# A change to a kernel

A Trainium2 kernel in raw Bass for eight cores. Each change is traced through the code before it is run; then its result is given, and at the end why.

## The reference

~~~python
import math
import jax, jax.numpy as jnp
from jax import lax
import numpy as np
D_MODEL = 1024
BATCH = 16
SEQ = 2048
DEPTH = 2
CHUNK = 64
N_MIXERS = 2
N_A = (DEPTH + 1) // 2
N_B = DEPTH // 2
CONV_W = 3
CONV_GROUPS = 16
HG_EXPAND = 128
HG_HEADS = D_MODEL // HG_EXPAND
HG_DV = D_MODEL // HG_HEADS
MEM_LEN = 256
X_HEADS = 4
X_HEAD_DIM = D_MODEL // X_HEADS
D_FF = ((8 * D_MODEL // 3 + 255) // 256) * 256
EPS = 1e-6
kernel_name = "hybrid_shortconv_hgrn2_memxattn"
def rmsnorm(x, g):
    xf = x.astype(jnp.float32)
    y = xf * lax.rsqrt(jnp.mean(xf * xf, axis=-1, keepdims=True) + EPS)
    return (y * g.astype(jnp.float32)).astype(x.dtype)
def short_conv_mixer(h, w_in, w_conv, w_out):
    s = h.shape[1]
    gb, gc, u = jnp.split(h @ w_in, 3, axis=-1)
    u = gc * u
    up = jnp.pad(u, ((0, 0), (CONV_W - 1, 0), (0, 0)))
    z = sum(w_conv[j] * up[:, j:j + s] for j in range(CONV_W))
    return (gb * z) @ w_out
def _gla_chunk_step(state, inp):
    q, k, v, logg = inp
    c = q.shape[2]
    b = jnp.cumsum(logg, axis=2)
    o_inter = jnp.einsum('bhtk,bhkv->bhtv', q * jnp.exp(b), state)
    tri = jnp.tril(jnp.ones((c, c), dtype=bool))
    dec = jnp.where(tri[None, None, :, :, None],
                    b[:, :, :, None, :] - b[:, :, None, :, :], -jnp.inf)
    attn = jnp.einsum('bhtk,bhsk,bhtsk->bhts', q, k, jnp.exp(dec))
    o_intra = jnp.einsum('bhts,bhsv->bhtv', attn, v)
    b_last = b[:, :, -1:, :]
    new_state = (jnp.exp(b_last[:, :, 0, :])[..., None] * state
                 + jnp.einsum('bhsk,bhsv->bhkv', k * jnp.exp(b_last - b), v))
    return new_state, o_inter + o_intra
def hgrn2_mixer(h, w_in, w_out, g_norm, lb):
    bsz, s, _ = h.shape
    q, f, i, og = jnp.split(h @ w_in, 4, axis=-1)
    q = jax.nn.silu(q.astype(jnp.float32))
    lbf = lb.astype(jnp.float32)
    g = lbf + (1.0 - lbf) * jax.nn.sigmoid(f.astype(jnp.float32))
    k = 1.0 - g
    logg = jnp.log(g)
    nc = s // CHUNK
    def to_chunks(t, d):
        return t.astype(jnp.float32).reshape(bsz, nc, CHUNK, HG_HEADS, d).transpose(1, 0, 3, 2, 4)
    xs = (to_chunks(q, HG_EXPAND), to_chunks(k, HG_EXPAND), to_chunks(i, HG_DV), to_chunks(logg, HG_EXPAND))
    s0 = jnp.zeros((bsz, HG_HEADS, HG_EXPAND, HG_DV), jnp.float32)
    _, o = lax.scan(_gla_chunk_step, s0, xs)
    o = o.transpose(1, 0, 3, 2, 4).reshape(bsz, s, HG_HEADS, HG_DV)
    o = rmsnorm(o, g_norm.reshape(HG_HEADS, HG_DV))
    o = o.reshape(bsz, s, D_MODEL).astype(h.dtype) * jax.nn.silu(og)
    return o @ w_out
def memory_cross_attn(h, mem_n, w_q, w_kv, w_o):
    bsz, s, _ = h.shape
    q = (h @ w_q).reshape(bsz, s, X_HEADS, X_HEAD_DIM)
    k, v = jnp.split(mem_n @ w_kv, 2, axis=-1)
    k = k.reshape(bsz, -1, X_HEADS, X_HEAD_DIM)
    v = v.reshape(bsz, -1, X_HEADS, X_HEAD_DIM)
    sc = jnp.einsum('bshd,bmhd->bhsm', q.astype(jnp.float32), k.astype(jnp.float32)) * (X_HEAD_DIM ** -0.5)
    p = jax.nn.softmax(sc, axis=-1).astype(h.dtype)
    o = jnp.einsum('bhsm,bmhd->bshd', p, v).reshape(bsz, s, D_MODEL)
    return o @ w_o
def swiglu(h, w_in, w_out):
    a, b = jnp.split(h @ w_in, 2, axis=-1)
    return (jax.nn.silu(a) * b) @ w_out
def setup_inputs(seed: int = 0) -> dict:
    key = jax.random.key(seed)
    ks = jax.random.split(key, 24)
    d = D_MODEL
    def w(k, shape, fan_in):
        return jax.random.normal(k, shape, jnp.float32) * fan_in ** -0.5
    def gain(k, shape):
        return 1.0 + 0.02 * jax.random.normal(k, shape, jnp.float32)
    return {
        "x": jax.random.normal(ks[0], (BATCH, SEQ, d), jnp.float32),
        "mem": jax.random.normal(ks[1], (BATCH, MEM_LEN, d), jnp.float32),
        "norm_mix": gain(ks[2], (DEPTH, d)),
        "conv_w_in": w(ks[3], (N_A, d, 3 * d), d),
        "conv_w": w(ks[4], (N_A, CONV_W, d), CONV_W),
        "conv_w_out": w(ks[5], (N_A, d, d), d),
        "hgrn_w_in": w(ks[6], (N_B, d, 4 * d), d),
        "hgrn_w_out": w(ks[7], (N_B, d, d), d),
        "hgrn_norm": gain(ks[8], (N_B, d)),
        "hgrn_lb": 0.5 * jax.random.normal(ks[9], (DEPTH, d), jnp.float32),
        "norm_xattn": gain(ks[10], (DEPTH, d)),
        "norm_mem": gain(ks[11], (DEPTH, d)),
        "xattn_w_q": w(ks[12], (DEPTH, d, d), d),
        "xattn_w_kv": w(ks[13], (DEPTH, d, 2 * d), d),
        "xattn_w_o": w(ks[14], (DEPTH, d, d), d),
        "norm_ffn": gain(ks[15], (DEPTH, d)),
        "ffn_w_in": w(ks[16], (DEPTH, d, 2 * D_FF), d),
        "ffn_w_out": w(ks[17], (DEPTH, D_FF, d), D_FF),
        "final_norm": gain(ks[18], (d,)),
    }
def reference(x, mem, norm_mix, conv_w_in, conv_w, conv_w_out, hgrn_w_in, hgrn_w_out, hgrn_norm, hgrn_lb,
              norm_xattn, norm_mem, xattn_w_q, xattn_w_kv, xattn_w_o, norm_ffn, ffn_w_in, ffn_w_out, final_norm):
    lb_all = jnp.cumsum(jax.nn.softmax(hgrn_lb.astype(jnp.float32), axis=0), axis=0)
    lb_all = lb_all - lb_all[0:1]
    for i in range(DEPTH):
        h = rmsnorm(x, norm_mix[i])
        if i % N_MIXERS == 0:
            j = i // N_MIXERS
            y = short_conv_mixer(h, conv_w_in[j], conv_w[j], conv_w_out[j])
        else:
            j = i // N_MIXERS
            y = hgrn2_mixer(h, hgrn_w_in[j], hgrn_w_out[j], hgrn_norm[j], lb_all[i])
        x = x + y
        h = rmsnorm(x, norm_xattn[i])
        x = x + memory_cross_attn(h, rmsnorm(mem, norm_mem[i]), xattn_w_q[i], xattn_w_kv[i], xattn_w_o[i])
        h = rmsnorm(x, norm_ffn[i])
        x = x + swiglu(h, ffn_w_in[i], ffn_w_out[i])
    return rmsnorm(x, final_norm)
~~~

## The kernel

This version passes the check below. Parts that the changes do not touch are left out, as marked.

~~~python
import numpy as np
from contextlib import ExitStack
import concourse.bass as bass
import concourse.mybir as mybir
from concourse.bass_utils import run_bass_kernel_spmd
F32 = mybir.dt.float32
BF16 = mybir.dt.bfloat16
ALU = mybir.AluOpType
AF = mybir.ActivationFunctionType
D = 1024
DFF = 2816
MEM = 256
EPS = 1e-6
NSLOT = 4
EPOCH = 4096
ENGINES = ("pe", "act", "dve", "pool", "sp")
class Op:
    __slots__ = ("eng", "fn", "reads", "writes", "dma", "idx", "waits", "signal", "count", "semkey")
    def __init__(self, eng, fn, reads, writes, dma):
        self.eng = eng
        self.fn = fn
        self.reads = tuple(reads)
        self.writes = tuple(writes)
        self.dma = dma
        self.waits = {}
        self.signal = False
        self.count = 0
        self.semkey = None
class Prog:
    def __init__(self):
        self.ops = []
    def add(self, eng, fn, reads=(), writes=(), dma=None):
        op = Op(eng, fn, reads, writes, dma)
        op.idx = len(self.ops)
        self.ops.append(op)
        return op
    def pe(self, fn, reads=(), writes=()):
        return self.add("pe", fn, reads, writes)
    def act(self, fn, reads=(), writes=()):
        return self.add("act", fn, reads, writes)
    def dve(self, fn, reads=(), writes=()):
        return self.add("dve", fn, reads, writes)
    def pool(self, fn, reads=(), writes=()):
        return self.add("pool", fn, reads, writes)
    def dma(self, q, stream, fn, reads=(), writes=()):
        return self.add(q, fn, reads, writes, dma=stream)
    def analyze(self, force_signal=()):
# ... lines 48 to 50 left out
        for op in self.ops:
# ... lines 52 to 64 left out
            for d in deps:
                a = self.ops[d]
                if a.dma is not None:
                    nd.append(d)
                    continue
                if op.dma is None and a.eng == op.eng and a.eng == "pe":
                    continue
                if d > best.get(a.eng, -1):
# ... lines 73 to 87 left out
        for op in self.ops:
            if not op.signal:
                continue
            if op.dma is not None:
                key = ("dma", op.dma)
                cnt[key] = cnt.get(key, 0) + 16
                op.count = cnt[key]
            else:
                r = raw.get(op.eng, 0)
                key = ("eng", op.eng, r // EPOCH)
# ... lines 98 to 119 left out
    def emit(self, sems, block, final_waits=()):
        per = {e: [o for o in self.ops if o.eng == e] for e in ENGINES}
        def run(name):
            def body(eng):
                for op in per[name]:
                    for k, v in op.waits.items():
                        eng.wait_ge(sems[k], v)
                    ins = op.fn(eng)
                    if op.signal:
                        ins.then_inc(sems[op.semkey], 16 if op.dma is not None else 1)
                if name == "sp":
                    for k, v in final_waits:
                        eng.wait_ge(sems[k], v)
            return body
# ... lines 134 to 138 left out
FFN_GROUPS = ((0, 8), (8, 8), (16, 6))
def layer_pieces(l):
    out = []
    if l % 2 == 0:
# ... lines 143 to 146 left out
        for p in range(2):
            out.append(("out", ("conv", p, 8), [("conv_w_out", j, 0, 8, p * 512, 512, 0)]))
    else:
        j = l // 2
        for p in range(4):
# ... lines 152 to 175 left out
def all_pieces():
    res = []
    for l in range(2):
        res.append(layer_pieces(l))
    return res
# ... lines 181 to 195 left out
def _fm(v):
    return np.asarray(v, np.float32).reshape(8, 128).T
CST_COLS = {}
def pack_consts(inputs):
    cols = []
    off = [0]
    def put(name, arr):
        CST_COLS[name] = (off[0], arr.shape[1])
        off[0] += arr.shape[1]
        cols.append(arr)
# ... lines 206 to 211 left out
    put("gn", _fm(inputs["hgrn_norm"][0]))
    for jj in range(3):
        put("cw%d" % jj, _fm(inputs["conv_w"][0][jj]))
    for jj in range(2):
        put("lb%d" % jj, _fm(inputs["hgrn_lb"][jj]))
    return np.ascontiguousarray(np.concatenate(cols, axis=1))
def const_tables():
    s = np.arange(128)
    tri = (s[:, None] <= s[None, :]).astype(np.float32)
    ident = np.eye(128, dtype=np.float32)
    return np.ascontiguousarray(np.concatenate([ident, tri], axis=1))
def build_program(S, NSEQ, nsub=6, final=True):
    NT = S // 512
    NL = S // 128
# ... lines 226 to 232 left out
    xd = nc.dram_tensor("xT", [NSEQ, D, S], F32, kind="ExternalInput").ap()
    md = nc.dram_tensor("memT", [NSEQ, D, MEM], F32, kind="ExternalInput").ap()
    wpd = nc.dram_tensor("wp", [npieces, 128, 8 * 512], F32, kind="ExternalInput").ap()
    cstd = nc.dram_tensor("cst", [128, ncst], F32, kind="ExternalInput").ap()
    ctabd = nc.dram_tensor("ctab", [128, 256], F32, kind="ExternalInput").ap()
    od = nc.dram_tensor("outT", [NSEQ, D, S], F32, kind="ExternalOutput").ap()
    P = Prog()
    es = ExitStack()
    sb = lambda name, shape, dt: es.enter_context(nc.sbuf_tensor(name, shape, dt))
    xT = sb("xT_sb", [128, 8, S], F32)
    hT = sb("hT_sb", [128, 8, S], BF16)
    aT = sb("aT_sb", [128, 8, S], BF16)
    slots = [sb("slot%d" % i, [128, 8, 512], BF16) for i in range(NSLOT)]
    NF, NB = 11, 12
    big = sb("F_sb", [128, NF, 512], F32)
# ... lines 248 to 275 left out
    psb = [es.enter_context(nc.psum_tensor("ps%d" % i, [128, 512], F32)) for i in range(8)]
    ps_state = {"n": 0}
    ps_state["ring"] = list(range(8))
    def nps():
        r = ps_state["ring"]
        b = r[ps_state["n"] % len(r)]
        ps_state["n"] += 1
        return b
    def cc(name, c=None):
        o, n = CST_COLS[name]
        if c is None:
            return cst[:, o:o + n]
        return cst[:, o + c:o + c + 1]
    P.dma("sp", "cst0", lambda e: e.dma_start(out=cst[:], in_=cstd), writes=["cst"])
    P.dma("sp", "cst1", lambda e: e.dma_start(out=ctab, in_=ctabd), writes=[("F", 10)])
    P.dve(lambda e: e.tensor_copy(out=identb[:], in_=ctab[:, 0:128]), reads=[("F", 10)], writes=["identb"])
    P.dve(lambda e: e.tensor_copy(out=maskb[:], in_=ctab[:, 128:256]), reads=[("F", 10)], writes=["maskb"])
# ... lines 293 to 303 left out
    def xtok(c, tt):
        return ("x", c, tt)
    def htok(tt):
        return ("h", tt)
    def atok(c, tt):
        return ("a", c, tt)
    def norm_squares(src_fn, N, reads, btmps, cs):
        for c in cs:
            bi = btmps[c % len(btmps)]
            P.act(lambda e, c=c, bi=bi: e.activation(out=Bp[bi][:, 0:N], in_=src_fn(c), func=AF.Square),
                  reads=[reads(c)], writes=[("B", bi)])
    def norm_sums(pb, N, btmps, cs):
        for c in cs:
            bi = btmps[c % len(btmps)]
            P.pe(lambda e, c=c, bi=bi: e.matmul(psb[pb][:, 0:N], lhsT=onesb[:], rhs=Bp[bi][:, 0:N],
                                                start=(c == 0), stop=(c == 7)),
                 reads=[("B", bi), "onesb"], writes=[("ps", pb)])
    def norm_root(N, ftmp, pb):
        P.act(lambda e: e.activation(out=Fp[ftmp][:, 0:N], in_=psb[pb][:, 0:N], func=AF.Ln,
                                     bias=EPS, scale=1.0 / D),
              reads=[("ps", pb)], writes=[("F", ftmp)])
        P.act(lambda e: e.activation(out=Fp[ftmp][:, 0:N], in_=Fp[ftmp][:, 0:N], func=AF.Exp, scale=-0.5),
              reads=[("F", ftmp)], writes=[("F", ftmp)])
    def norm_apply(src_fn, g_name, N, reads, out_fn, out_writes, ftmp, cs):
        for c in cs:
            P.dve(lambda e, c=c: e.scalar_tensor_tensor(out=out_fn(c), in0=src_fn(c), scalar=cc(g_name, c),
                                                        in1=Fp[ftmp][:, 0:N], op0=ALU.mult, op1=ALU.mult),
                  reads=[reads(c), ("F", ftmp), "cst"], writes=[out_writes(c)])
    def norm_scale(src_fn, g_name, N, reads, out_fn, out_writes, ftmp, pb):
        norm_root(N, ftmp, pb)
        norm_apply(src_fn, g_name, N, reads, out_fn, out_writes, ftmp, range(8))
    def norm_tile(src_fn, g_name, N, reads, out_fn, out_writes, ftmp, btmps):
        pb = nps()
        n = len(btmps)
        for c0 in range(0, 8, n):
            cs = range(c0, min(8, c0 + n))
            norm_squares(src_fn, N, reads, btmps, cs)
            norm_sums(pb, N, btmps, cs)
        norm_scale(src_fn, g_name, N, reads, out_fn, out_writes, ftmp, pb)
    pending = []
    def flush():
        while pending:
            pending.pop(0)()
    def norm_late(src_fn, g_name, N, reads, out_fn, out_writes, ftmp, after=None):
        btmps = list(range(8))
        norm_squares(src_fn, N, reads, btmps, range(8))
        def rest():
            pb = nps()
            norm_sums(pb, N, btmps, range(8))
            norm_scale(src_fn, g_name, N, reads, out_fn, out_writes, ftmp, pb)
            if after is not None:
                after()
        pending.append(rest)
    def out_stage(slot, stok, info, after_tile=None):
        _, p, nkc = info
        for tt in range(NT):
            ts = slice(tt * 512, (tt + 1) * 512)
            for mo in range(4):
                pb = nps()
                ca = p * 4 + mo
                for kc in range(nkc):
                    P.pe(lambda e, kc=kc, mo=mo, pb=pb, ts=ts: e.matmul(
                        psb[pb][:], lhsT=slot[:, kc, mo * 128:(mo + 1) * 128], rhs=aT[:, kc, ts],
                        start=(kc == 0), stop=(kc == nkc - 1)),
                        reads=[stok, atok(kc, tt)], writes=[("ps", pb)])
                P.dve(lambda e, ca=ca, pb=pb, ts=ts: e.tensor_tensor(out=xT[:, ca, ts], in0=psb[pb][:],
                                                                     in1=xT[:, ca, ts], op=ALU.add),
                      reads=[("ps", pb), xtok(ca, tt)], writes=[xtok(ca, tt)])
            if after_tile is not None:
                after_tile(tt)
    def norm_args(g_name, tt):
        ts = slice(tt * 512, (tt + 1) * 512)
        return (lambda c: xT[:, c, ts], g_name, 512, lambda c: xtok(c, tt), lambda c: hT[:, c, ts], lambda c: htok(tt))
    def norm_one(g_name, tt, late=None):
        args = norm_args(g_name, tt)
        if late is None:
            norm_tile(*args, ftmp=9 + tt % 2, btmps=list(range(8)))
        else:
            norm_late(*args, ftmp=late)
    def lagged(g_name, late):
        def hook(tt):
            if tt >= 1:
                norm_one(g_name, tt - 1)
            if tt == NT - 1:
                norm_one(g_name, tt, late)
        return hook
    vstate = {"n": 0}
    def conv_in(slot, stok, m, tts):
        for tt in tts:
            ts = slice(tt * 512, (tt + 1) * 512)
# ... lines 394 to 396 left out
            if tt == 0:
                P.pool(lambda e, vb=vb: e.memset(vb[:, 0:2], 0.0), writes=[vtk])
            else:
                P.pool(lambda e, vb=vb: e.tensor_copy(out=vb[:, 0:2], in_=car[:, m, :]), reads=[("car", m)], writes=[vtk])
            pbs = []
            for sec in range(3):
                pb = nps()
                pbs.append(pb)
                for kc in range(8):
                    P.pe(lambda e, kc=kc, sec=sec, pb=pb, ts=ts: e.matmul(
                        psb[pb][:], lhsT=slot[:, kc, sec * 128:(sec + 1) * 128], rhs=hT[:, kc, ts],
                        start=(kc == 0), stop=(kc == 7)),
                        reads=[stok, htok(tt)], writes=[("ps", pb)])
            pgb, pgc, pu = pbs
            fu, fz = 2 + (tt % 2), 4 + (tt % 2)
# ... lines 412 to 419 left out
            P.act(lambda e, vb=vb, fz=fz, m=m: e.activation(out=Fp[fz], in_=vb[:, 2:514], func=AF.Copy,
                                                            scale=cc("cw2", m)),
                  reads=[vtk, "cst"], writes=[("F", fz)])
            P.dve(lambda e, vb=vb, fz=fz, m=m: e.scalar_tensor_tensor(out=Fp[fz], in0=vb[:, 1:513],
# ... lines 424 to 430 left out
            P.dve(lambda e, pgb=pgb, fz=fz, m=m, ts=ts: e.tensor_tensor(out=aT[:, m, ts], in0=psb[pgb][:],
                                                                        in1=Fp[fz], op=ALU.mult),
                  reads=[("ps", pgb), ("F", fz)], writes=[atok(m, tt)])
    def conv_stage(take, free, after):
        held = [take() for _ in range(4)]
        k = 0
        for tts in ((0, 1), (2,), (3,)):
            for m in range(4):
                for tt in tts:
                    conv_in(*held[m], m, (tt,))
                    if k in after:
                        after[k]()
                    k += 1
                if tts == (3,):
                    free()
        for m in range(4, 8):
            conv_in(*take(), m, range(NT))
            free()
    def ffn_in(slot, stok, lc0):
        for tt in range(NT):
            if tt == 1:
                flush()
            ts = slice(tt * 512, (tt + 1) * 512)
            for l2 in range(2):
                pa, pbk = nps(), nps()
                for (pb, co) in ((pa, l2 * 128), (pbk, 256 + l2 * 128)):
                    for kc in range(8):
                        P.pe(lambda e, kc=kc, pb=pb, co=co, ts=ts: e.matmul(
                            psb[pb][:], lhsT=slot[:, kc, co:co + 128], rhs=hT[:, kc, ts],
                            start=(kc == 0), stop=(kc == 7)),
                            reads=[stok, htok(tt)], writes=[("ps", pb)])
                fs = 6 + ((2 * tt + l2) % 2)
                lc = lc0 + l2
# ... lines 464 to 468 left out
    def bfview(ap, n):
        return ap.rearrange("p a b -> p (a b)").bitcast(BF16).rearrange("p (c t) -> p c t", c=n)
    memf = big[:, 0:4, :].rearrange("p a (b t) -> p (a b) t", b=2)
    memn = bfview(big[:, 4:6, :], 8)
    kT = bfview(big[:, 6:8, :], 8)
    vT = bsm[:, 8:12, :].rearrange("p a (b t) -> p (a b) t", b=2)
    Mh = aT[:, 0:4, :].rearrange("p a (b t) -> p (a b) t", b=2)
    VW = aT[:, 4:8, :].rearrange("p a (b t) -> p (a b) t", b=2)
    PT = [bfview(big[:, 4 * i:4 * i + 4, :], 8) for i in range(2)]
    PT_tok = [[("F", 4 * i + j) for j in range(4)] for i in range(2)]
    Ex = [big[:, 8:10, :].rearrange("p a b -> p (a b)"),
          gqk[:, 0:2, :].rearrange("p a b -> p (a b)")[:, 0:2048].bitcast(F32)]
    Ex_tok = [[("F", 8), ("F", 9)], [("gq", 0), ("gq", 1)]]
    Pn = [gqk[:, 2 + i, 0:1024] for i in range(2)]
    def m_tok(c):
        return [atok(c // 2, 2 * (c % 2)), atok(c // 2, 2 * (c % 2) + 1)]
    def w_tok(j):
        return m_tok(8 + j)
    def xa_mem(seq):
        mv = md[seq].rearrange("(c p) t -> p c t", p=128)
        P.dma("sp", "mem", lambda e: e.dma_start(out=memf, in_=mv), writes=[("F", i) for i in range(4)])
    def xa_memnorm(l):
        norm_tile(lambda c: memf[:, c, :], "g_mem%d" % l, MEM, lambda c: ("F", c // 2),
                  lambda c: memn[:, c, :], lambda c: ("F", 4 + c // 4), ftmp=8, btmps=[8, 9, 10, 11])
    def copy_out(k, out, src, scale, reads, writes):
        if k % 2 == 0:
            P.act(lambda e: e.activation(out=out, in_=src, func=AF.Copy, scale=scale), reads=reads, writes=writes)
        elif scale == 1.0:
            P.dve(lambda e: e.tensor_copy(out=out, in_=src), reads=reads, writes=writes)
        else:
            P.dve(lambda e: e.tensor_scalar(out=out, in0=src, scalar1=scale, scalar2=None, op0=ALU.mult),
                  reads=reads, writes=writes)
    def xa_chan(slot, stok, p, dst, dtok, scale):
        for jj in range(2):
            pb = nps()
            for k2 in range(2):
                j = jj * 2 + k2
                for kc in range(8):
                    P.pe(lambda e, kc=kc, j=j, k2=k2, pb=pb: e.matmul(
                        psb[pb][:, k2 * 256:(k2 + 1) * 256], lhsT=slot[:, kc, j * 128:(j + 1) * 128], rhs=memn[:, kc, :],
                        start=(kc == 0 and k2 == 0), stop=(kc == 7 and k2 == 1)),
                        reads=[stok, ("F", 4), ("F", 5)], writes=[("ps", pb)])
            d0 = p * 4 + jj * 2
            copy_out(jj, dst[:, d0:d0 + 2, :].rearrange("p a b -> p (a b)"), psb[pb][:], scale, [("ps", pb)], dtok(d0))
    def xa_fold(slot, stok, p):
        for cq in range(4):
            c = p * 4 + cq
            for hp in range(2):
                pb = nps()
                for h2 in range(2):
                    h = hp * 2 + h2
                    for dd in range(2):
                        P.pe(lambda e, h=h, h2=h2, dd=dd, pb=pb, cq=cq: e.matmul(
                            psb[pb][:, h2 * 256:(h2 + 1) * 256], lhsT=slot[:, 2 * h + dd, cq * 128:(cq + 1) * 128],
                            rhs=kT[:, 2 * h + dd, :], start=(h2 == 0 and dd == 0), stop=(h2 == 1 and dd == 1)),
                            reads=[stok, ("F", 6), ("F", 7)], writes=[("ps", pb)])
                copy_out(hp, Mh[:, c, hp * 512:(hp + 1) * 512], psb[pb][:], 1.0, [("ps", pb)], m_tok(c))
    def xa_vw(slot, stok, p):
        for j in range(8):
            h, mc = j // 2, j % 2
            pb = nps()
            for dd in range(2):
                P.pe(lambda e, dd=dd, pb=pb, h=h, mc=mc: e.matmul(
                    psb[pb][:], lhsT=vT[:, 2 * h + dd, mc * 128:(mc + 1) * 128], rhs=slot[:, 2 * h + dd, :],
                    start=(dd == 0), stop=(dd == 1)),
                    reads=[stok, ("B", 8 + h)], writes=[("ps", pb)])
            copy_out(j, VW[:, j, p * 512:(p + 1) * 512], psb[pb][:], 1.0, [("ps", pb)], w_tok(j))
    def xa_stage(take, free, g_next):
        S_BANKS, T_BANKS, O_BANKS = [0, 1, 2, 3], [4, 5], [6, 7]
        ps_state["ring"] = list(range(8))
        scale = 1.0 / 16.0
        for p in range(2):
            xa_chan(*take(), p, kT, lambda d0: [("F", 6 + d0 // 4)], scale)
            free()
        for p in range(2):
            xa_fold(*take(), p)
            free()
            if p == 0:
                flush()
        NS = 4 * NT
        nout = {"n": 0}
        def scores(k):
            e_i = k % 2
            tt = k // 4
            tk = slice(k * 128, (k + 1) * 128)
            for hp in range(2):
                pb = S_BANKS[2 * e_i + hp]
                for c in range(8):
                    P.pe(lambda e, c=c, hp=hp, pb=pb: e.matmul(
                        psb[pb][:], lhsT=hT[:, c, tk], rhs=Mh[:, c, hp * 512:(hp + 1) * 512],
                        start=(c == 0), stop=(c == 7)),
                        reads=[htok(tt)] + m_tok(c), writes=[("ps", pb)])
            for hp in range(2):
                pb = S_BANKS[2 * e_i + hp]
                P.dve(lambda e, hp=hp, pb=pb: e.tensor_reduce(
                    out=xmx[e_i][:, 2 * hp:2 * hp + 2], in_=psb[pb][:].rearrange("p (h t) -> p h t", h=2),
                    axis=mybir.AxisListType.X, op=ALU.max, negate=True),
                    reads=[("ps", pb)], writes=[("xmx", e_i, hp)])
                for h2 in range(2):
                    h = 2 * hp + h2
                    P.act(lambda e, h=h, h2=h2, pb=pb: e.activation(
                        out=Ex[e_i][:, h * 256:(h + 1) * 256], in_=psb[pb][:, h2 * 256:(h2 + 1) * 256], func=AF.Exp,
                        bias=xmx[e_i][:, h:h + 1], scale=1.0, accum_out=xden[e_i][:, h:h + 1]),
                        reads=[("ps", pb), ("xmx", e_i, hp)], writes=Ex_tok[e_i] + [("xden", e_i)])
        def normalise(k):
            e_i = k % 2
            P.dve(lambda e: e.reciprocal(out=xden[e_i][:], in_=xden[e_i][:]), reads=[("xden", e_i)],
                  writes=[("xden", e_i)])
            rb = xden[e_i][:].unsqueeze(2).to_broadcast([128, 4, 256])
            P.pool(lambda e: e.tensor_tensor(out=Pn[e_i].rearrange("p (h t) -> p h t", h=4),
                                             in0=Ex[e_i].rearrange("p (h t) -> p h t", h=4), in1=rb, op=ALU.mult),
                   reads=Ex_tok[e_i] + [("xden", e_i)], writes=[("gk", e_i)])
        def turn(k):
            e_i, tt, s_ = k % 2, k // 4, k % 4
            pb = T_BANKS[k % 2]
            pv = psb[pb][:].bitcast(BF16)
            for j in range(8):
                P.pe(lambda e, j=j: e.transpose(pv[:, j * 128:(j + 1) * 128], Pn[e_i][:, j * 128:(j + 1) * 128], identb[:]),
                     reads=[("gk", e_i), "identb"], writes=[("ps", pb)])
            P.act(lambda e: e.activation(out=PT[tt % 2][:, :, s_ * 128:(s_ + 1) * 128],
                                         in_=pv[:, 0:1024].rearrange("p (j t) -> p j t", j=8), func=AF.Copy),
                  reads=[("ps", pb)], writes=PT_tok[tt % 2])
        def emit_out(tt, q):
            ts = slice(tt * 512, (tt + 1) * 512)
            for ca in (2 * q, 2 * q + 1):
                pb = O_BANKS[nout["n"] % 2]
                nout["n"] += 1
                for j in range(8):
                    P.pe(lambda e, j=j, ca=ca, pb=pb: e.matmul(
                        psb[pb][:], lhsT=VW[:, j, ca * 128:(ca + 1) * 128], rhs=PT[tt % 2][:, j, :],
                        start=(j == 0), stop=(j == 7)),
                        reads=PT_tok[tt % 2] + w_tok(j), writes=[("ps", pb)])
                P.dve(lambda e, ca=ca, pb=pb: e.tensor_tensor(out=xT[:, ca, ts], in0=psb[pb][:], in1=xT[:, ca, ts],
                                                              op=ALU.add),
                      reads=[("ps", pb), xtok(ca, tt)], writes=[xtok(ca, tt)])
            a = norm_args(g_next, tt)
            norm_squares(a[0], 512, a[3], list(range(8)), (2 * q, 2 * q + 1))
        LAG = 2
        for k in range(NS + LAG + 4):
            if k < NS:
                scores(k)
            if 2 <= k < 6:
                ps_state["ring"] = O_BANKS
                if k < 4:
                    xa_chan(*take(), k - 2, vT, lambda d0: [("B", 8 + d0 // 2)], 1.0)
                else:
                    xa_vw(*take(), k - 4)
                free()
            n = k - 4 - LAG
            m = n - 4
            if m >= 0:
                tt = m // 4
                a = norm_args(g_next, tt)
                if m % 4 == 0:
                    pb = T_BANKS[k % 2] if k >= NS + LAG else T_BANKS[(k + 1) % 2]
                    norm_sums(pb, 512, list(range(8)), range(8))
                    norm_root(512, 10, pb)
                norm_apply(*a, 10, (2 * (m % 4), 2 * (m % 4) + 1))
            if n >= 0:
                emit_out(n // 4, n % 4)
            if LAG - 1 <= k < NS + LAG - 1:
                normalise(k - LAG + 1)
            if LAG <= k < NS + LAG:
                turn(k - LAG)
        ps_state["ring"] = list(range(8))
        def rest():
            a = norm_args(g_next, NT - 1)
            pb = nps()
            norm_sums(pb, 512, list(range(8)), range(8))
            norm_scale(*a, 9, pb)
        pending.append(rest)
    def gla_stage(take, free):
        ps_state["ring"] = [0, 1, 2]
        for i in range(2):
            P.dve(lambda e, i=i: e.memset(gat[i], 0.0), writes=[("B", 8 + i)])
        XF = bsm[:, 10:12, :].rearrange("p a b -> p (a b)").bitcast(F32)
        TH = ((0, 1), (2, 3))
        LB, EM = (4, 5), (6, 7)
        SQ = ((8, 9), (10, 11))
# ... lines 648 to 650 left out
        def F(i):
            return XF if i == 11 else big[:, i, :]
        def ft(*ix):
            out = []
            for i in ix:
                out.extend([("B", 10), ("B", 11)] if i == 11 else [("F", i)])
            return out
        def pss():
            b = 3 + small["n"] % 2
            small["n"] += 1
            return b
        def pair(ix):
            return big[:, ix[0]:ix[0] + 2, :]
        def heads(ap):
            return ap.rearrange("p (h t) -> p h t", h=2)
        def fm_block(u, s, col):
            p, tt = units[u]
            slot, stk = wts[p][s]
            ts = slice(tt * 512, (tt + 1) * 512)
            pb = nps()
            for kc in range(8):
                P.pe(lambda e, kc=kc: e.matmul(psb[pb][:], lhsT=slot[:, kc, col:col + 128], rhs=hT[:, kc, ts],
                                               start=(kc == 0), stop=(kc == 7)),
                     reads=[stk, htok(tt)], writes=[("ps", pb)])
            return pb
        fbank = {}
        def d_f(u, h):
            fbank[h] = fm_block(u, 0, 256 + h * 128)
        def e_f(u, h):
            t, pb = TH[u % 2][h], fbank[h]
            P.act(lambda e: e.activation(out=F(t), in_=psb[pb][:], func=AF.Tanh, scale=0.5),
                  reads=[("ps", pb)], writes=ft(t))
        def d_q(u, h):
            t = SQ[u % 2][h]
            pb = fm_block(u, 0, h * 128)
            P.act(lambda e: e.activation(out=F(t), in_=psb[pb][:], func=AF.Silu),
                  reads=[("ps", pb)], writes=ft(t))
        def d_og(u, h):
            p, tt = units[u]
            ca = 2 * p + h
            pb = fm_block(u, 1, 256 + h * 128)
            P.act(lambda e: e.activation(out=aT[:, ca, tt * 512:(tt + 1) * 512], in_=psb[pb][:], func=AF.Silu),
                  reads=[("ps", pb)], writes=[atok(ca, tt)])
        def d_i(u, i):
            p, tt = units[u]
            par = u % 2
            slot, stk = wts[p][1]
            pb = nps()
            for t2 in range(2):
                tk = slice(tt * 512 + (2 * i + t2) * 128, tt * 512 + (2 * i + t2 + 1) * 128)
                for kc in range(8):
                    P.pe(lambda e, kc=kc, t2=t2, tk=tk: e.matmul(
                        psb[pb][:, t2 * 256:(t2 + 1) * 256], lhsT=hT[:, kc, tk], rhs=slot[:, kc, 0:256],
                        start=(kc == 0 and t2 == 0), stop=(kc == 7 and t2 == 1)),
                        reads=[stk, htok(tt)], writes=[("ps", pb)])
            P.dve(lambda e: e.tensor_copy(out=gv[par][:, i, :], in_=psb[pb][:]),
                  reads=[("ps", pb)], writes=[("B", 2 + 2 * par + i)])
        def logs(u):
            p, tt = units[u]
            for h in range(2):
                hd = 2 * p + h
                P.act(lambda e, h=h, hd=hd: e.activation(out=F(LB[h]), in_=F(TH[u % 2][h]), func=AF.Ln,
                                                         scale=half[:, hd:hd + 1], bias=hbias[:, hd:hd + 1]),
                      reads=ft(TH[u % 2][h]) + ["half", "hbias"], writes=ft(LB[h]))
        def scan(u, h):
            P.dve(lambda e: e.tensor_tensor_scan(out=F(LB[h]), data0=F(LB[h]),
                                                 data1=zcol[:, 0:1].to_broadcast([128, 512]), initial=0.0,
                                                 op0=ALU.add, op1=ALU.add),
                  reads=ft(LB[h]) + ["zcol"], writes=ft(LB[h]))
        def centre(u):
# ... lines 721 to 728 left out
            if tt > 0:
                P.pool(lambda e: e.tensor_tensor(out=gdm[g][:, :, 0], in0=gbm[g][:, :, 0], in1=gcar[:], op=ALU.add),
                      reads=[("gbm", g), "gcar"], writes=[("gdm", g)])
            else:
                P.pool(lambda e: e.memset(gdm[g][:, :, 0], 0.0), writes=[("gdm", g)])
            P.pool(lambda e: e.tensor_tensor(out=gcar[:], in0=lb[:, :, 511], in1=gbm[g][:, :, 3], op=ALU.subtract),
                  reads=ft(*LB) + [("gbm", g)], writes=["gcar"])
        def shift(u):
            g = u % 3
            lb = pair(LB)
            bb = gbm[g][:].rearrange("p h c -> p (h c)").unsqueeze(2).to_broadcast([128, 8, 128])
            lbv = lb.rearrange("p h (c t) -> p (h c) t", c=4)
            P.pool(lambda e: e.tensor_tensor(out=lbv, in0=lbv, in1=bb, op=ALU.subtract),
                   reads=ft(*LB) + [("gbm", g)], writes=ft(*LB))
        def powers(u):
            p, tt = units[u]
            par, g = u % 2, u % 3
            P.act(lambda e: e.activation(out=pair(EM), in_=pair(LB), func=AF.Exp, scale=-1.0),
                  reads=ft(*LB), writes=ft(*EM))
            P.dve(lambda e: e.scalar_tensor_tensor(out=gk[par], in0=pair(TH[par]), scalar=1.0, in1=pair(EM),
                                                   op0=ALU.subtract, op1=ALU.mult),
                  reads=ft(*(TH[par] + EM)), writes=[("gk", par)])
            P.act(lambda e: e.activation(out=pair(LB), in_=pair(LB), func=AF.Exp), reads=ft(*LB), writes=ft(*LB))
            P.act(lambda e: e.activation(out=gdm[g][:], in_=gdm[g][:], func=AF.Exp),
                  reads=[("gdm", g)], writes=[("gdm", g)])
        def queries(u):
            p, tt = units[u]
            par = u % 2
            for h in range(2):
                hd = 2 * p + h
                P.dve(lambda e, h=h, hd=hd: e.scalar_tensor_tensor(out=gq[par][:, h, :], in0=F(SQ[par][h]),
                                                                   scalar=nhalf[:, hd:hd + 1], in1=F(LB[h]),
                                                                   op0=ALU.mult, op1=ALU.mult),
                      reads=ft(SQ[par][h], LB[h]) + ["nhalf"], writes=[("gq", par)])
        def decay(u, c):
            g = u % 3
            dd = gdm[g][:, :, c].unsqueeze(2).to_broadcast([128, 2, 128])
            P.dve(lambda e: e.tensor_tensor(out=heads(gTb[:, c, :]), in0=heads(gU[:]), in1=dd, op=ALU.mult),
                  reads=["gU", ("gdm", g)], writes=[("gTb", c)])
            P.pool(lambda e: e.tensor_tensor(out=heads(gT[:]), in0=heads(gU[:]), in1=dd, op=ALU.mult),
                   reads=["gU", ("gdm", g)], writes=["gT"])
        obank = {}
        def gain(u, c):
            o, pb = (c % 2) * 256, obank[c // 2]
            P.dve(lambda e: e.tensor_tensor(out=gU[:], in0=psb[pb][:, o:o + 256], in1=gT[:], op=ALU.add),
                  reads=[("ps", pb), "gT"], writes=["gU"])
# ... lines 775 to 806 left out
        def outer(u, i):
            par = u % 2
            pb = obank[i] = 5 if i == 0 else pss()
            for c2 in range(2):
                c = 2 * i + c2
                for h in range(2):
                    j = c2 * 2 + h
                    P.pe(lambda e, j=j, c=c, h=h: e.matmul(
                        psb[pb][:, j * 128:(j + 1) * 128], lhsT=gkt[:, c * 2 + h, :],
                        rhs=gv[par][:, c // 2, (c % 2) * 256 + h * 128:(c % 2) * 256 + (h + 1) * 128],
                        start=(j == 0), stop=(j == 3)),
                        reads=[("B", 6), ("B", 7), ("B", 2 + 2 * par + c // 2)], writes=[("ps", pb)])
        def reads_out(u, c):
            par, tt = u % 2, units[u][1]
            i, c2 = c // 2, c % 2
            po = 6 + i
            first = (tt == 0 and c == 0)
            for h in range(2):
                j = h * 2 + c2
                P.pe(lambda e, j=j, h=h: e.matmul(
                    psb[po][:, j * 128:(j + 1) * 128],
                    lhsT=gv[par][:, i, c2 * 256 + h * 128:c2 * 256 + (h + 1) * 128],
                    rhs=gat[i][:, j, :], start=(c2 == 0 and h == 0), stop=False),
                    reads=[("B", 2 + 2 * par + i), ("B", 8 + i)], writes=[("ps", po)])
            if first:
                return
            for h in range(2):
                j = h * 2 + c2
                P.pe(lambda e, j=j, h=h: e.matmul(
                    psb[po][:, j * 128:(j + 1) * 128], lhsT=gTb[:, c, h * 128:(h + 1) * 128],
                    rhs=gq[par][:, h, c * 128:(c + 1) * 128], start=False, stop=(c2 == 1 and h == 1)),
                    reads=[("gTb", c), ("gq", par)], writes=[("ps", po)])
        def square(i):
            P.act(lambda e: e.activation(out=Bp[i], in_=psb[6 + i][:], func=AF.Square),
                  reads=[("ps", 6 + i)], writes=[("B", i)])
        ssb = {}
        def sumsq(i):
            ssb[i] = pq = pss()
            P.pe(lambda e: e.matmul(psb[pq][:], lhsT=onesb[:], rhs=Bp[i], start=True, stop=True),
                 reads=[("B", i), "onesb"], writes=[("ps", pq)])
        def close(u, i):
            p, tt = units[u]
            r, pq = EM[i], ssb[i]
            P.act(lambda e: e.activation(out=F(r), in_=psb[pq][:], func=AF.Ln, bias=EPS, scale=1.0 / 128.0),
                  reads=[("ps", pq)], writes=ft(r))
            P.act(lambda e: e.activation(out=F(r), in_=F(r), func=AF.Exp, scale=-0.5), reads=ft(r), writes=ft(r))
            tk = slice(tt * 512 + i * 256, tt * 512 + (i + 1) * 256)
            P.pool(lambda e: e.tensor_tensor(out=heads(F(r)), in0=aT[:, 2 * p:2 * p + 2, tk], in1=heads(F(r)), op=ALU.mult),
                   reads=[atok(2 * p, tt), atok(2 * p + 1, tt)] + ft(r), writes=ft(r))
        def finish(u, i):
            p, tt = units[u]
            r = EM[i]
            tk = slice(tt * 512 + i * 256, tt * 512 + (i + 1) * 256)
            for h in range(2):
                P.dve(lambda e, h=h: e.scalar_tensor_tensor(out=aT[:, 2 * p + h, tk],
                                                            in0=psb[6 + i][:, h * 256:(h + 1) * 256],
                                                            scalar=cc("gn", 2 * p + h),
                                                            in1=F(r)[:, h * 256:(h + 1) * 256],
                                                            op0=ALU.mult, op1=ALU.mult),
                      reads=[("ps", 6 + i), "cst"] + ft(r), writes=[atok(2 * p + h, tt)])
        def start_state(u):
            if units[u][1] == 0:
                P.dve(lambda e: e.memset(gT[:], 0.0), writes=["gT"])
            else:
                decay(u, 0)
        NU = len(units)
        def period(n):
            def at(k):
                return k if 0 <= k < NU else None
            b, m, d, e = at(n - 1), at(n), at(n + 1), at(n + 2)
            if m is not None:
# ... lines 878 to 891 left out
            if e is not None:
                p1 = units[e][0]
                if p1 not in wts:
                    if wts:
                        free(2)
                    wts[p1] = (take(), take())
                d_f(e, 0)
            if m is not None:
# ... lines 900 to 907 left out
            if n == -2:
                flush()
            if b is not None:
                sumsq(1)
# ... lines 912 to 952 left out
        for n in range(-2, NU + 1):
            period(n)
        free(2)
        ps_state["ring"] = list(range(8))
    steps = []
    outs = []
    pidx0 = [0, len(pcs[0])]
    SUBOF = {"conv_in": 0, "gla": 0, "xa": 1, "ffn_in": 2}
# ... lines 961 to 965 left out
    def load_tile(seq, tt, reads=()):
        ts = slice(tt * 512, (tt + 1) * 512)
        P.dma("sp", "xin%d" % tt, lambda e: e.dma_start(out=xT[:, :, ts], in_=xv[seq][:, :, ts]),
              reads=list(reads), writes=[xtok(c, tt) for c in range(8)])
    def load_early(seq, tt):
        ts = slice(tt * 512, (tt + 1) * 512)
        P.dma("sp", "xe%d" % tt, lambda e: e.dma_start(out=xe[tt], in_=xv[seq][:, :, ts]), writes=xe_all[tt])
    def norm_early(tt):
        ts = slice(tt * 512, (tt + 1) * 512)
        norm_tile(lambda c: xe[tt][:, c, :], "g_mix0", 512, xe_tok[tt], lambda c: hT[:, c, ts], lambda c: htok(tt),
                  ftmp=tt % 2, btmps=list(range(8)))
    def load_first(seq):
        for c in range(8):
            P.dma("sp", "xc%d" % c, lambda e, c=c: e.dma_start(out=xT[:, c, 0:512], in_=xd[seq, c * 128:(c + 1) * 128, 0:512]),
                  writes=[xtok(c, 0)])
        load_tile(seq, 1)
        refill(reads=[xtok(0, 1)])
        for tt in range(2, NT):
            load_tile(seq, tt, reads=[("slot", 3)])
        for tt in range(2):
            norm_one("g_mix0", tt)
    for seq in range(NSEQ):
        if seq == 0:
            steps.append((None, lambda s, t: load_first(0)))
        def fin_args(tt):
            ts = slice(tt * 512, (tt + 1) * 512)
            return (lambda c: xT[:, c, ts], "g_fin", 512, lambda c: xtok(c, tt), lambda c: xT[:, c, ts],
                    lambda c: xtok(c, tt))
        def store(tt, seq=seq):
            ts = slice(tt * 512, (tt + 1) * 512)
            outs.append(P.dma("sp", "out%d" % tt, lambda e: e.dma_start(out=ov[seq][:, :, ts], in_=xT[:, :, ts]),
                              reads=[xtok(c, tt) for c in range(8)], writes=[("out", seq, tt)]))
        def fin_hook(tt, seq=seq, store=store, fin_args=fin_args):
            if tt == 0 and seq + 1 < NSEQ:
                norm_early(1)
            if tt >= 1:
                norm_tile(*fin_args(tt - 1), ftmp=tt % 2, btmps=list(range(8)))
                store(tt - 1)
            if tt == NT - 1:
                if seq + 1 < NSEQ:
                    def after():
                        store(tt)
                        for t2 in (2, 3, 0, 1):
                            load_tile(seq + 1, t2)
                    norm_late(*fin_args(tt), ftmp=10, after=after)
                else:
                    norm_tile(*fin_args(tt), ftmp=0, btmps=list(range(8)))
                    store(tt)
        def early_hook(tt):
            if tt == NT - 1:
                norm_early(0)
        subs = []
        for l in range(2):
            for j, (kind, info, _) in enumerate(pcs[l]):
                sub = SUBOF.get(kind)
                if kind == "out":
                    sub = {"conv": 0, "hgrn": 0, "xa": 1, "ffn": 2}[info[0]]
                gsub = l * 3 + sub
                if gsub >= nsub:
                    continue
                if not subs or subs[-1][0] != gsub:
                    subs.append((gsub, l, sub, []))
                subs[-1][3].append((pidx0[l] + j, kind, info))
        def gname_of(k):
            _, l, sub, _ = subs[k]
            return ["g_mix%d", "g_xa%d", "g_ffn%d"][sub] % l
        for k, (gsub, l, sub, plist) in enumerate(subs):
            last_sub = (k == len(subs) - 1)
            gpieces = []
            for ip, (pi, kind, info) in enumerate(plist):
                last = (ip == len(plist) - 1)
                if kind == "conv_in":
                    gpieces.append(pi)
                    if len(gpieces) == 8:
                        after = {0: flush, 5: (lambda: norm_one("g_mix0", 2)), 9: (lambda: norm_one("g_mix0", 3))}
                        steps.append((tuple(gpieces), lambda take, free, after=after: conv_stage(take, free, after)))
                elif kind == "out":
                    hook = None
                    if last and last_sub:
                        hook = fin_hook
                    elif last:
                        g = gname_of(k + 1)
                        hook = lagged(g, 9 if sub == 0 else 7)
                    elif sub == 0:
                        steps.append((None, lambda s, t, seq=seq: xa_mem(seq)))
                        def hook(tt, l=l):
                            if tt == NT - 1:
                                xa_memnorm(l)
                    elif last_sub and ip == len(plist) - 2 and seq + 1 < NSEQ:
                        hook = early_hook
                    steps.append((pi, lambda s, t, info=info, hook=hook: out_stage(s, t, info, hook)))
                elif kind == "ffn_in":
                    steps.append((pi, lambda s, t, lc0=info: ffn_in(s, t, lc0)))
                    if last_sub and ip + 1 < len(plist) and plist[ip + 1][1] == "out" and ip == len(plist) - 3 and seq + 1 < NSEQ:
                        steps.append((None, lambda s, t, seq=seq: (load_early(seq + 1, 0), load_early(seq + 1, 1))))
                elif kind == "xa":
                    gpieces.append(pi)
                    if len(gpieces) == 8:
                        steps.append((tuple(gpieces), lambda take, free, g=gname_of(k + 1): xa_stage(take, free, g)))
                elif kind == "gla":
                    gpieces.append(pi)
                    if len(gpieces) == 8:
                        steps.append((tuple(gpieces), gla_stage))
    order = []
    for st in steps:
        if st[0] is None:
            continue
        order.extend(st[0] if isinstance(st[0], tuple) else (st[0],))
    feed = {"issued": 0, "taken": 0, "freed": 0}
    def refill(reads=(), limit=None):
        while feed["issued"] < len(order) and feed["issued"] < (feed["freed"] + NSLOT if limit is None else limit):
            k = feed["issued"]
            pi, slot = order[k], slots[k % NSLOT]
            P.dma("pool", "w%d" % (k % NSLOT), lambda e, pi=pi, slot=slot: e.dma_start(
                out=slot[:].rearrange("p a b -> p (a b)"), in_=wpd[pi]), reads=list(reads), writes=[("slot", k % NSLOT)])
            feed["issued"] += 1
    def take():
        k = feed["taken"]
        feed["taken"] += 1
        return slots[k % NSLOT], ("slot", k % NSLOT)
    def free(n=1):
        feed["freed"] += n
        refill()
    refill(limit=1)
    for st in steps:
        if st[0] is None:
            st[1](None, None)
        elif isinstance(st[0], tuple):
            st[1](take, free)
        else:
            st[1](*take())
            free()
    P.analyze(force_signal=outs)
    sems = {k: es.enter_context(nc.semaphore("s_" + "_".join(str(x) for x in k))) for k in P.semkeys}
# ... lines 1100 to 1104 left out
_CACHE = {}
def kernel(**inputs):
    inputs = {k: np.asarray(v) for k, v in inputs.items()}
    x = inputs["x"]
    B, S, _ = x.shape
# ... lines 1110 to 1127 left out
~~~

## The check

Each version is built for the chip and then run in the instruction-level simulator with its race detector on. The run must end, and the outputs must be finite and agree with the reference within bounds. A version can fail by a data race, a semaphore race, a deadlock, NaN or inf, wrong values, a read of memory that it has not written, or a refusal by the build. The simulator fills memory that was never written with NaN and refuses most reads of bytes that still belong to an earlier tile.

## Change 1, to the kernel above

~~~diff
--- before.py
+++ after.py
@@ -341,19 +341,22 @@
             norm_sums(pb, N, btmps, cs)
         norm_scale(src_fn, g_name, N, reads, out_fn, out_writes, ftmp, pb)
     pending = []
-    def flush():
-        while pending:
+    def flush(n=None):
+        while pending and n != 0:
             pending.pop(0)()
+            n = None if n is None else n - 1
     def norm_late(src_fn, g_name, N, reads, out_fn, out_writes, ftmp, after=None):
         btmps = list(range(8))
         norm_squares(src_fn, N, reads, btmps, range(8))
-        def rest():
+        def sums():
             pb = nps()
             norm_sums(pb, N, btmps, range(8))
-            norm_scale(src_fn, g_name, N, reads, out_fn, out_writes, ftmp, pb)
-            if after is not None:
-                after()
-        pending.append(rest)
+            norm_root(N, ftmp, pb)
+        pending.append(sums)
+        for q in range(4):
+            pending.append(lambda q=q: norm_apply(src_fn, g_name, N, reads, out_fn, out_writes, ftmp, (2 * q, 2 * q + 1)))
+        if after is not None:
+            pending.append(after)
     def out_stage(slot, stok, info, after_tile=None):
         _, p, nkc = info
         for tt in range(NT):
@@ -498,7 +501,7 @@
         else:
             P.dve(lambda e: e.tensor_scalar(out=out, in0=src, scalar1=scale, scalar2=None, op0=ALU.mult),
                   reads=reads, writes=writes)
-    def xa_chan(slot, stok, p, dst, dtok, scale):
+    def xa_chan(slot, stok, p, dst, dtok, scale, alt):
         for jj in range(2):
             pb = nps()
             for k2 in range(2):
@@ -509,7 +512,7 @@
                         start=(kc == 0 and k2 == 0), stop=(kc == 7 and k2 == 1)),
                         reads=[stok, ("F", 4), ("F", 5)], writes=[("ps", pb)])
             d0 = p * 4 + jj * 2
-            copy_out(jj, dst[:, d0:d0 + 2, :].rearrange("p a b -> p (a b)"), psb[pb][:], scale, [("ps", pb)], dtok(d0))
+            copy_out(jj * alt, dst[:, d0:d0 + 2, :].rearrange("p a b -> p (a b)"), psb[pb][:], scale, [("ps", pb)], dtok(d0))
     def xa_fold(slot, stok, p):
         for cq in range(4):
             c = p * 4 + cq
@@ -522,7 +525,7 @@
                             psb[pb][:, h2 * 256:(h2 + 1) * 256], lhsT=slot[:, 2 * h + dd, cq * 128:(cq + 1) * 128],
                             rhs=kT[:, 2 * h + dd, :], start=(h2 == 0 and dd == 0), stop=(h2 == 1 and dd == 1)),
                             reads=[stok, ("F", 6), ("F", 7)], writes=[("ps", pb)])
-                copy_out(hp, Mh[:, c, hp * 512:(hp + 1) * 512], psb[pb][:], 1.0, [("ps", pb)], m_tok(c))
+                copy_out(0, Mh[:, c, hp * 512:(hp + 1) * 512], psb[pb][:], 1.0, [("ps", pb)], m_tok(c))
     def xa_vw(slot, stok, p):
         for j in range(8):
             h, mc = j // 2, j % 2
@@ -533,21 +536,21 @@
                     start=(dd == 0), stop=(dd == 1)),
                     reads=[stok, ("B", 8 + h)], writes=[("ps", pb)])
             copy_out(j, VW[:, j, p * 512:(p + 1) * 512], psb[pb][:], 1.0, [("ps", pb)], w_tok(j))
+            if j % 2 == 1:
+                yield
     def xa_stage(take, free, g_next):
         S_BANKS, T_BANKS, O_BANKS = [0, 1, 2, 3], [4, 5], [6, 7]
         ps_state["ring"] = list(range(8))
         scale = 1.0 / 16.0
         for p in range(2):
-            xa_chan(*take(), p, kT, lambda d0: [("F", 6 + d0 // 4)], scale)
+            xa_chan(*take(), p, kT, lambda d0: [("F", 6 + d0 // 4)], scale, 0)
             free()
         for p in range(2):
             xa_fold(*take(), p)
             free()
-            if p == 0:
-                flush()
         NS = 4 * NT
         nout = {"n": 0}
-        def scores(k):
+        def scores(k, between=None):
             e_i = k % 2
             tt = k // 4
             tk = slice(k * 128, (k + 1) * 128)
@@ -558,6 +561,8 @@
                         psb[pb][:], lhsT=hT[:, c, tk], rhs=Mh[:, c, hp * 512:(hp + 1) * 512],
                         start=(c == 0), stop=(c == 7)),
                         reads=[htok(tt)] + m_tok(c), writes=[("ps", pb)])
+                    if between is not None and c % 4 == 3:
+                        next(between)
             for hp in range(2):
                 pb = S_BANKS[2 * e_i + hp]
                 P.dve(lambda e, hp=hp, pb=pb: e.tensor_reduce(
@@ -606,13 +611,17 @@
         LAG = 2
         for k in range(NS + LAG + 4):
             if k < NS:
-                scores(k)
-            if 2 <= k < 6:
                 ps_state["ring"] = O_BANKS
-                if k < 4:
-                    xa_chan(*take(), k - 2, vT, lambda d0: [("B", 8 + d0 // 2)], 1.0)
-                else:
-                    xa_vw(*take(), k - 4)
+                vw = xa_vw(*take(), k - 4) if 4 <= k < 6 else None
+                scores(k, vw)
+                if vw is not None:
+                    free()
+            if 1 <= k < 6:
+                ps_state["ring"] = T_BANKS
+                flush(1)
+            if 2 <= k < 4:
+                ps_state["ring"] = O_BANKS
+                xa_chan(*take(), k - 2, vT, lambda d0: [("B", 8 + d0 // 2)], 1.0, 1)
                 free()
             n = k - 4 - LAG
             m = n - 4
@@ -1045,7 +1054,7 @@
                         hook = fin_hook
                     elif last:
                         g = gname_of(k + 1)
-                        hook = lagged(g, 9 if sub == 0 else 7)
+                        hook = lagged(g, 10 if sub == 0 else 7)
                     elif sub == 0:
                         steps.append((None, lambda s, t, seq=seq: xa_mem(seq)))
                         def hook(tt, l=l):
~~~

### Trace

1. The diff, hunk by hunk.
   - `flush(n=None)` gains a count. `norm_late` now queues one closure for sums and root, four for two-chunk applies, and then `after`.
   - `xa_chan` gains `alt`, which steers `copy_out` between ACT and DVE.
   - `xa_fold` always copies with index 0, on ACT.
   - `xa_vw` becomes a generator that yields after every odd `j`.
   - `xa_stage` loses its `flush()` between the folds, and `scores` gains `between`.
   - The k loop takes the `xa_vw` slots before `scores`, drains one pending item at k=1..5 with the ring set to banks 4 and 5, and runs the V channel at k=2,3.
   - The late norm after a mixer uses F10 in place of F9.

2. `flush`. With n=None, `n != 0` stays true and the list is emptied, as before. With n=1 one closure is popped, n becomes 0 and the loop ends. The callers `after = {0: flush, ...}`, `ffn_in` at `tt == 1`, and `if n == -2: flush()` pass nothing, so they drain everything. For the final norm, `after` (store, then loads) is queued behind the four applies, so its order is kept. `lambda q=q` binds q, and the other names are fixed arguments of that call. The pairs (0,1), (2,3), (4,5), (6,7) cover all eight chunks.

3. Does the queue drain before its data is needed? The mixer's late norm has no `after`, so five items are queued. k=1 runs sums and root; k=2, 3, 4, 5 run the applies. `scores(k)` reads `htok(k // 4)`, so tile 3 is first read at k=12. Tiles 0 to 2 were normalised in full by the `lagged` hook. Older leftovers are drained by conv_stage at its first call and by the gla stage at n=-2, so no stale item shifts the count. This closes at k=5 against k=12.

4. Do the squares survive that long? `norm_squares` fills B0 to B7 at the last out tile, and `norm_sums` reads them at k=1. Between them come the kT channel (F6, F7), the folds (aT chunks 0 to 3), and `scores(0)` and `scores(1)`, which write none of B0 to B7. V goes to `("B", 8 + d0 // 2)`, B8 to B11, and only from k=2. The memory norm uses `btmps=[8, 9, 10, 11]`. The next writer of B0 to B7 is `emit_out`, with n = k - 6 >= 0, so k=6. xT tile 3, which the applies read, is changed only from n=12 on. Both sources are intact.

5. F10 now holds the root from k=1 through k=5. `Ex[0]` is `big[:, 8:10, :]`, F8 and F9, and `scores(0)` writes it at k=0. Keeping F9 would have mixed the root with the exponentials: `scores(2)` rewrites F8 and F9 at k=2. With `lagged(g, 10 ...)` the root sits outside Ex. PT covers F0 to F7, and memn and kT are F4 to F7. The next writer of F10 is `norm_root(512, 10, pb)` at m=0, k=10. The preceding user, `norm_one` for tile 1, is earlier in program order and carries the `("F", 10)` token. The change of buffer is what makes the delay legal.

6. PSUM at k=1. `ps_state["ring"] = T_BANKS` precedes `flush(1)`, so sums land in bank 4 or 5. The first `turn` comes at k=2 and uses bank 4. Its transposes declare `("ps", pb)`, as do the matmuls and the Ln read, so reuse is a tracked dependency. The sums start with `start=(c == 0)` and form one complete group, issued after `scores(1)` has closed its groups in banks 2 and 3. No group is open in the chosen bank.

7. Generator count. `scores` calls `next` at c=3 and c=7 for hp=0 and 1: four calls. `xa_vw` yields after j=1, 3, 5, 7: four yields. The fourth call emits j=6, 7 with their copies and stops at the yield, so StopIteration cannot arise and all eight blocks are emitted. `*take()` is evaluated when the generator object is made, so slot order remains K, K, fold, fold, V, V, VW, VW. `free()` comes after `scores` returns, so the refill is recorded after every read of that slot.

8. Do the interleaved matmuls disturb the open score groups? At k=4, scores use banks 0 and 1; at k=5, banks 2 and 3. The ring is set to `O_BANKS` before `scores`, so VW blocks alternate over 6 and 7. The Trainium skill's PSUM page says a first matmul clears written-bits only in its own bank and quadrants, so a start in bank 6 leaves bank 0's partial sum accumulating. A third VW block in a bank carries the bank token against the copy that reads it.

9. Order of V and VW. V is written at k=2 (p=0, heads 0 and 1) and k=3 (p=1, heads 2 and 3); the first VW read of `("B", 8 + h)` is inside `scores(4)`. VW fills aT chunks 4 to 7, disjoint from Mh in chunks 0 to 3, at k=4 and 5. `emit_out` first reads VW at k=6. The memn reads at k=2,3 finish in program order before PT[1], which overlaps F4 to F7, is first written by `turn(4)` at k=6.

10. Could the new issue order deadlock? Every op is appended to one list, and each new read has its producer earlier in that list; each queue keeps list order, so these dependencies point backwards. Parts of analyze and emit are left out; the token declarations they consume are complete for the moved ops.

11. Operand legality. `jj * 0` and `copy_out(0, ...)` select an ACT Copy with a float scale, PSUM fp32 to SBUF bf16, within ACT's PSUM read access. The destinations kT and Mh keep their tokens. The V calls pass `alt` 1, and both visible callers supply the new argument. No allocation grows.

12. Weighing. The riskiest new access is the root in a shared F buffer held across k=1..5, together with squares held in B0 to B7. The move to F10 and the first `emit_out` at k=6 close them; the four-for-four yield count closes the generator. No fault was found, so the forecast is that the version passes.

Verdict before the run: it passes the check (chance of passing: 93 in 100).

### Result

The version passed the check. It also gave the right result on a Trainium2 chip.

## Why change 1 passed

A near version gave wrong values:

~~~text
output 0 (16, 2048, 1024): relative error 9.070e-02 (under 2e-2 is asked for); farthest at (6, 23, 444): -2.0832667350769043 for 1.4060683250427246
~~~

From that version to this one (the hunks that bear on the fault; 4 others are left out):

~~~diff
--- before.py
+++ after.py
@@ -605,14 +612,15 @@
         for k in range(NS + LAG + 4):
             if k < NS:
-                scores(k)
-            if k == 1:
+                ps_state["ring"] = O_BANKS
+                vw = xa_vw(*take(), k - 4) if 4 <= k < 6 else None
+                scores(k, vw)
+                if vw is not None:
+                    free()
+            if 1 <= k < 6:
                 ps_state["ring"] = T_BANKS
-                flush()
-            if 2 <= k < 6:
+                flush(1)
+            if 2 <= k < 4:
                 ps_state["ring"] = O_BANKS
-                if k < 4:
-                    xa_chan(*take(), k - 2, vT, lambda d0: [("B", 8 + d0 // 2)], 1.0, 1)
-                else:
-                    xa_vw(*take(), k - 4)
+                xa_chan(*take(), k - 2, vT, lambda d0: [("B", 8 + d0 // 2)], 1.0, 1)
                 free()
             n = k - 4 - LAG
@@ -1047,5 +1055,5 @@
                     elif last:
                         g = gname_of(k + 1)
-                        hook = lagged(g, 9 if sub == 0 else 7)
+                        hook = lagged(g, 10 if sub == 0 else 7)
                     elif sub == 0:
                         steps.append((None, lambda s, t, seq=seq: xa_mem(seq)))
~~~

The delayed norm holds its root in one F buffer while attention is already running. `lagged(g, 10 if sub == 0 else 7)` keeps it right. `Ex[0]` is `big[:, 8:10, :]`, so F8 and F9 hold block 0's exponentials from `scores(0)` at k=0 until `normalise(0)`, which is emitted at k=1 after the flush. F10 lies outside `Ex`, `PT` (F0 to F7) and kT; its next writer is `norm_root(512, 10, pb)` at k=10, while the last apply is at k=5.

The near version flushed at `if k == 1:` with `ftmp` 9. Its root was therefore written over F9 between those two ops: columns 512 to 1023, heads 2 and 3 of tokens 0 to 127. The ("F", 9) tokens order the accesses, so there is no race; the ordered overwrite gives finite wrong probabilities. The message's farthest element, token 23, lies in that first block. The message does not name the buffer, and F10 as the only edit was not run. In the kernel before the change, `flush()` between the folds finished with F9 before `scores(0)`.

The deciding rule comes from the code: ordering tokens do not keep a value alive past another write. With the applies spread to k=5, F9 would also be rewritten by `scores(2)` and `scores(4)`.

The trace in hindsight. The forecast was right. Step 5 decided it: F10 lies outside `Ex`, and its next writer comes at k=10. Step 5 gave only the rewrite by `scores(2)` as the danger of F9; the earlier damage, the root falling on block 0's exponentials before `normalise(0)` at k=1, went unmentioned, though the same line closes it. The pass settles the doubts on the four yields, the life of the squares in B0 to B7 and the banks. Step 10 rests partly on `analyze` and `emit`, which are left out in part.

To carry over. When a deferred step is moved into a loop, list the live values of every scratch buffer it writes at its new place, from their producer to their last reader; dependency tokens order an overwrite but do not prevent it.
